# A change to a kernel

A Trainium2 kernel in raw Bass. Each change is traced through the code before it is run; then its result is given, and at the end why.

## The inputs

From the reference program:

~~~python
D_MODEL = 1024
BATCH = 1
SEQ = 256
DEPTH = 2
N_GROUPS = 4
GROUP_W = D_MODEL // N_GROUPS
EPS = 1e-6
MLSTM_HEADS = 4
MLSTM_DH = GROUP_W // MLSTM_HEADS
MLSTM_CONV = 4
MLSTM_CHUNK = 64
MLA_HEADS = 4
MLA_NOPE = 64
MLA_ROPE = 32
MLA_V = GROUP_W // MLA_HEADS
MLA_Q_RANK = 192
MLA_KV_RANK = 128
ROPE_BASE = 10000.0
Q_BLOCK = 128
GLA_HEADS = 4
GLA_DK = GROUP_W // (2 * GLA_HEADS)
GLA_DV = GROUP_W // GLA_HEADS
GLA_GATE_RANK = 16
GLA_TAU = 16.0
GLA_CHUNK = 64
CONV_CH = GROUP_W
CONV_WIDTH = 31
D_FF = 256 * ((8 * D_MODEL // 3 + 255) // 256)
N_EXPERTS = 8
TOP_K = 2
MOE_BLOCK = 256
N_DENSE = (DEPTH + 1) // 2
N_MOE = DEPTH // 2
IN_SPLITS = (
    2 * MLSTM_HEADS * MLSTM_DH,
    MLSTM_HEADS * MLSTM_DH,
    MLSTM_HEADS * MLSTM_DH,
    2 * MLSTM_HEADS,
    MLA_Q_RANK,
    MLA_KV_RANK,
    MLA_ROPE,
    GLA_HEADS * GLA_DK,
    GLA_HEADS * GLA_DK,
    GLA_HEADS * GLA_DV,
    GLA_HEADS * GLA_DV,
    GLA_GATE_RANK,
    2 * CONV_CH,
)
~~~

The reference program's inputs, by name, type and shape:

~~~text
x: float32 [1, 256, 1024]
positions: int32 [1, 256]
norm1_g: float32 [2, 1024]
w_in: float32 [2, 1024, 2680]
mlstm_conv_w: float32 [2, 4, 512]
mlstm_conv_b: float32 [2, 512]
mlstm_gate_b: float32 [2, 8]
mla_q_norm_g: float32 [2, 192]
mla_w_uq: float32 [2, 192, 384]
mla_kv_norm_g: float32 [2, 128]
mla_w_ukv: float32 [2, 128, 512]
gla_w_alpha: float32 [2, 16, 128]
gla_b_alpha: float32 [2, 128]
conv_w: float32 [2, 31, 256]
conv_b: float32 [2, 256]
conv_ln_g: float32 [2, 256]
conv_ln_b: float32 [2, 256]
fuse_g: float32 [2, 1024]
w_out: float32 [2, 1024, 1024]
norm2_g: float32 [2, 1024]
ffn_w_gate: float32 [1, 1024, 2816]
ffn_w_up: float32 [1, 1024, 2816]
ffn_w_down: float32 [1, 2816, 1024]
moe_router: float32 [1, 1024, 8]
moe_w_gate: float32 [1, 8, 1024, 2816]
moe_w_up: float32 [1, 8, 1024, 2816]
moe_w_down: float32 [1, 8, 2816, 1024]
final_norm_g: float32 [1024]
~~~

## The kernel

This version passes the check below. Parts that the changes do not touch are left out, as marked.

~~~python
import math
from contextlib import ExitStack
import numpy as np
import concourse.bass as bass
from concourse import mybir
F32 = mybir.dt.float32
F32R = mybir.dt.float32r
I32 = mybir.dt.int32
U32 = mybir.dt.uint32
ALU = mybir.AluOpType
ACT = mybir.ActivationFunctionType
AX_X = mybir.AxisListType.X
LN_EXP = "natural_log_exp_and_others"
P = 128
EPS = 1e-6
NEG = -1e30
PIECE = 2048
RING = 11
SPLIT = 3
# ... lines 20 to 54 left out
            order += [("d0", c - 1), ("d1", c - 1)]
    return order + [("d0", LAST)]
# ... lines 57 to 67 stand in the diff
SEGS = 11
SEG = 256
# ... lines 70 to 74 left out
    return 2 if j in HALF_JOBS else 3
def banks_of(j):
# ... lines 77 to 88 stand in the diff
    return early + LANDED * len(range(v, g_end, DEEP))
def product_end(c):
# ... lines 91 to 96 left out
    def done(self, ins):
        self.n += 1
        ins.then_inc(self.sem, 1)
    def wait(self, lag=0):
        if self.n > lag:
            self.eng.wait_ge(self.sem, self.n - lag)
def build(nc, x, positions, norm1_g, w_in, mlstm_conv_w, mlstm_conv_b, mlstm_gate_b,
# ... lines 104 to 107 left out
    DEPTH, D, _ = w_in.shape
    S = x.shape[1]
    TT = S // P
    KD = D // P
    HEADS = 4
# ... lines 113 to 122 left out
    assert N_FFN % RING == 0 and N_FFN % SPLIT == 0
    ctx = ExitStack()
    def sb(name, shape, dt=F32, where=ctx):
        return where.enter_context(nc.sbuf_tensor(name, shape, dt))
# ... lines 127 to 166 stand in the diff
        h = sb("h", [P, TT, D])
        ident = sb("ident", [P, P])
# ... lines 169 to 172 left out
        with ExitStack() as part:
# ... lines 174 to 190 left out
        before = sb("before", [P, P])
        cols = sb("cols", [P, 3, P])
        gate_b = sb("gate_b", [P, DEPTH, 8])
        with ExitStack() as part:
            ln_gb = sb("ln_gb", [P, 2, 256], F32, part)
        with ExitStack() as part:
            sel = sb("sel", [P, TT, P], F32, part)
# ... lines 198 to 203 stand in the diff
        ang = sb("ang", [P, 2, TT, 16])
        turn = sb("turn", [P, 2, TT, 16])
# ... lines 206 to 236 left out
        with ExitStack() as part:
            un = sb("un", [P, TT, D], F32, part)
            probs = un[:, :, :].rearrange("p t d -> p (t d)")
        with ExitStack() as part:
# ... lines 241 to 243 left out
            gx = sb("gx", [P, S], F32, part)
# ... lines 245 to 255 stand in the diff
            gsig = y[:, 0, 0:2 * S].rearrange("p (c n) -> p c n", c=2)
# ... lines 257 to 261 left out
            zl = sb("zl", [P, TT, 376], F32, part)
# ... lines 263 to 277 left out
        with ExitStack() as part:
# ... lines 279 to 283 left out
            zeros = sb("zeros", [P, D], F32, part)
        with ExitStack() as part:
            scaled = sb("scaled", [P, 512], F32, part)
            sb("pad_scaled", [P, 512], F32, part)
            fin_g = sb("fin_g", [P, D], F32, part)
            raw_slots = sb("raw_slots", [P, 2, PIECE], F32, part)
            norm_sq = sb("norm_sq", [P, D], F32, part)
# ... lines 291 to 296 stand in the diff
        uTl = sb("uTl", [P, KD, S], F32R)
        with ExitStack() as part:
# ... lines 299 to 320 left out
        with ExitStack() as part:
            low_raw = sb("low_raw", [P, SPLIT, PIECE], F32, part)
# ... lines 323 to 326 left out
        xrows_q = xrows[:, :].rearrange("p (j d) -> p j d", j=4)
# ... lines 328 to 333 left out
        bank = [ctx.enter_context(nc.psum_tensor(f"bank{i}", [P, 512], F32)) for i in range(8)]
# ... lines 335 to 360 left out
        for name in (
# ... lines 362 to 366 left out
                "grs_ready", "gv_ready", "masks_ready", "qconv_ready", "kconv_ready", "qk_sig", "qk_ready", "conv_done",
# ... lines 368 to 370 left out
                "gla_exp", "gla_qk", "x_ready", "s_ready", "dt_ready", "pt_ready", "num_ready",
                "y_m", "qT_tr", "kT_tr", "qT_ready", "kT_ready", "sc_ready", "smax_ready", "p_ready",
                "p_tr", "pT_ready", "pv_ready", "y_a", "ga_ready", "gs_ready", "go_ready",
# ... lines 374 to 380 stand in the diff
                "scat_ready", "added", "scaled_ready", "row_ready", "rows_written", "places_ready", "back_in", "out_ready", "end_moved",
                "act_chain", "dve_chain", "pool_chain"):
            sems[name] = ctx.enter_context(nc.semaphore(name))
        loaded = [ctx.enter_context(nc.semaphore(f"loaded{i}")) for i in range(N_LOADED)]
# ... lines 385 to 391 stand in the diff
        def col(i):
            return cols[:, i // P, i % P:i % P + 1]
# ... lines 394 to 399 stand in the diff
            return s["norm_tr"], steps_before(3 * l + 1) + 4
# ... lines 401 to 431 left out
        def banks_before(j):
            return CHUNKS + before_of(j, banks_of) if isinstance(j, int) else 3 * j + (CHUNKS + before_of(N_JOBS, banks_of) - 3 * N_JOBS)
        def ends_before(j):
            if isinstance(j, int):
# ... lines 436 to 438 left out
            return before_of(j, lambda m: 2 if m in HALF_JOBS else 3)
# ... lines 440 to 447 stand in the diff
                return [(0, 512, 2, P)] if b < 4 else [(0, P, 0, 64)]
# ... lines 449 to 455 left out
        def _(sp):
            def load(n, dst_src):
                if BEFORE_OF[n] is not None:
                    sp.wait_ge(s["low_ready"], BEFORE_OF[n] + 1)
                assert len(dst_src) == 2
                for dst, src in dst_src:
                    sp.dma_start(dst, src).then_inc(loaded[SLOT_OF[n]], 16)
# ... lines 463 to 482 left out
            def load_ffn(n0, l, wg, wu, wd):
                for i, (kind, c) in enumerate(FFN_ORDER):
                    n = n0 + i
                    if i == EARLY:
                        sp.wait_ge(*mixers_done(l))
# ... lines 488 to 503 left out
            for t in range(TT):
                sp.dma_start(h[:, t, :], x[0, t * P:(t + 1) * P, :]).then_inc(s[f"x{t}_in"], 16)
            for p in range(N_IN):
                if p == 4:
                    sp.wait_ge(s["rows_in"], 16 * 11)
# ... lines 509 to 516 left out
            def expert(e, j):
# ... lines 518 to 520 left out
                for p, (kind, i) in enumerate(MOE_ORDER):
                    g = N_FFN * j + p
                    if not isinstance(j, int):
                        if p >= RING:
                            sp.wait_ge(s["piece_used"], used_of(j, p - RING))
# ... lines 526 to 540 stand in the diff
                    else:
                        src = (wu if kind == "u" else wg)[:, 0, PIECE * i:PIECE * i + PIECE]
                    if isinstance(j, int) and g == N_JOBS * N_FFN - 1:
                        sp.dma_start(dst[:, 0:D], src[:, 0:D]).then_inc(moe_loaded[place_of(j, p)], 16)
                        sp.dma_start(dst[:, D:2 * D], src[:, D:2 * D]).then_inc(s["end_moved"], 16)
                    else:
                        sp.dma_start(dst, src).then_inc(moe_loaded[place_of(j, p)], 16)
# ... lines 548 to 550 left out
            sp.dma_start(fin_g[:, :], bc(final_norm_g.rearrange("(a d) -> a d", a=1), [P, D])).then_inc(s["fin_in"], 16)
            sp.wait_ge(s["jobs_ready"], 1)
            for j in range(1, E):
                expert(expert_of(j), j)
            sp.wait_ge(s["jobs_ready"], 2)
            n_over = sp.value_load(jobs_i[0:1, OVER:OVER + 1], min_val=0, max_val=OVER)
            with sp.If(n_over > 0):
                with sp.Fori(E, n_over + E) as j:
                    sp.wait_ge(s["piece_used"], used_of(j - 1, N_FFN - 1))
                    expert(sp.value_load(jobs_i[0:1, bass.ds(j - E, 1)], min_val=0, max_val=E - 1), j)
            sp.wait_ge(s["out_ready"], 2)
            sp.dma_start(out[0, 0:P, :], h[:, 0, :]).then_inc(s["end_moved"], 16)
            sp.wait_ge(s["out_ready"], 3)
            sp.dma_start(out[0, P:2 * P, 512:D], h[:, 1, 512:D]).then_inc(s["end_moved"], 16)
            sp.wait_ge(s["end_moved"], 16 * 4)
        @block.gpsimd
        def _(pool):
# ... lines 568 to 597 left out
            rows = lambda i, n: stage[i:i + n, 0, :]
# ... lines 599 to 611 left out
            for l in range(DEPTH):
                pool.dma_start(gate_b[:, l, :], bc(mlstm_gate_b[l:l + 1, :], [P, 8])).then_inc(s["gateb_in"], 16)
# ... lines 614 to 643 left out
            for l in range(DEPTH):
# ... lines 645 to 678 left out
                    angles()
                split_low("a")
# ... lines 681 to 686 stand in the diff
                    pool.dma_start(ln_gb[:, i, :], bc(src[l:l + 1, :], [P, 256])).then_inc(s["ln_in"], 16)
                pool.wait_ge(s["gla_cum"], l + 1)
                split_low("mk")
                pool.wait_ge(s["mcum_ready"], 2 * l + 1)
                pool.tensor_tensor(cumf[:, :], mrun[:, :], cumf[:, :], ALU.add).then_inc(s["mcum_ready"], 1)
# ... lines 692 to 699 left out
                for i, op in ((0, ALU.subtract), (1, ALU.add)):
                    out_ = slice(64 + 16 * i, 80 + 16 * i)
                    pool.tensor_tensor(qtok[:, :, :, out_], rt[:, 2 * i, :, 0:4, :], rt[:, 2 * i + 1, :, 0:4, :], op)
                    last = pool.tensor_tensor(ktok[:, :, :, out_], bc(rt[:, 2 * i, :, 4:5, :], [P, TT, HEADS, 16]),
                                              bc(rt[:, 2 * i + 1, :, 4:5, :], [P, TT, HEADS, 16]), op)
                last.then_inc(s["rot_ready"], 1)
                split_low("gqk")
                split_low("rg0")
# ... lines 708 to 717 stand in the diff
                for i, part in enumerate((q[:, 0:P], q[:, P:S], k[:, 0:P], k[:, 0:P], k[:, P:S])):
                    last = pool.tensor_tensor(gE[:, i, :], gE[:, i, :], part, ALU.mult)
                last.then_inc(s["gla_qk"], 1)
                pool.wait_ge(s["qk_sig"], l + 1)
                pool.tensor_tensor(qkc[:, :, :], qkc[:, :, :], qksg[:, :, :], ALU.mult).then_inc(s["qk_ready"], 1)
# ... lines 723 to 730 left out
                pool.wait_ge(s["y_c"], l + 1)
# ... lines 732 to 735 left out
                if l == 0:
                    pool.wait_ge(*mixers_done(0))
                    chain.done(pool.memset(zeros[:, :], 0.0))
                    chain.wait()
# ... lines 740 to 768 stand in the diff
                pool.dma_start(by_row[t, :, :, :], turned).then_inc(s["rows_written"], 16)
# ... lines 770 to 809 left out
            def gather_rows(n):
                if n > 1:
                    pool.wait_ge(s["xT_tr"], n - 1)
                else:
                    pool.wait_ge(s["first_T"], 2)
# ... lines 815 to 833 left out
            for i in range(2 * TT):
                if i == 0:
                    pool.wait_ge(s["rows_written"], TABLED + 16 * scatters_before(E - 1))
                    pool.wait_ge(s["xT_tr"], E - 1)
                else:
                    pool.wait_ge(s["h_ready"], 12 + i)
                pool.dma_start(back[:, :], by_tile[i // 2, :, i % 2, :]).then_inc(s["back_in"], 16)
        @block.scalar
        def _(act):
            chain = Chain(act, s["act_chain"])
            def split_high(n, width=PIECE):
                act.wait_ge(loaded[SLOT_OF[n]], 32 * FILL_OF[n])
                if n >= SPLIT:
                    act.wait_ge(s["piece_used"], n - SPLIT + 1)
                act.activation(high[:, n % SPLIT, 0:width], slot(n)[:, 0:width], ACT.Copy).then_inc(s["high_ready"], 1)
            def tile_rstd(t, k=None, squares=un, halves=False):
                if halves:
                    for i in range(2):
                        act.wait_ge(s["h_ready"], 4 * k + 2 * t + i + 1)
# ... lines 853 to 857 left out
                else:
                    if k is not None:
                        act.wait_ge(s["h_ready"], 4 * k + 2 * t + 2)
# ... lines 861 to 870 left out
            def tile_gains(k, first, t, banks, steps=range(4)):
                for g in steps:
                    act.wait_ge(s["norm_tr"], steps_before(k) + 4 * t + g + 1)
                    for i in range(2):
                        kd = 2 * g + i
# ... lines 876 to 878 left out
            def gains_of(k, first, at, g, b):
                act.wait_ge(s["norm_tr"], steps_before(k) + at + 1)
                for i in range(2):
                    kd = 2 * g + i
                    last = act.activation(uTh[:, kd, :], bank[b][:, i * S:(i + 1) * S], ACT.Copy, scale=col(first + kd))
                last.then_inc(s["uth_ready"], 1)
            def normalize_group(l, at):
                g = FUSE_ORDER[at]
# ... lines 887 to 893 stand in the diff
                chain.wait()
# ... lines 895 to 923 left out
            for l in range(DEPTH):
# ... lines 925 to 931 left out
                if l:
# ... lines 933 to 940 left out
                    act.wait_ge(s["piece_used"], n - SPLIT + 1)
                    act.activation(high[:, n % SPLIT, 0:PIECE // 2], slot(n)[:, 0:PIECE // 2], ACT.Copy).then_inc(s["b_half"], 1)
                    tile_gains(3 * l, NORM1 + KD * l, 1, START_BANKS[l])
                    act.activation(high[:, n % SPLIT, PIECE // 2:], slot(n)[:, PIECE // 2:], ACT.Copy).then_inc(s["high_ready"], 1)
# ... lines 945 to 968 left out
                act.activation(zl[:, 0, :], bank[PAIR_BANKS["l"][0]][:, 0:376], ACT.Copy).then_inc(s["zl_ready"], 1)
                used("l1")
                act.activation(zl[:, 1, :], bank[PAIR_BANKS["l"][1]][:, 0:376], ACT.Copy).then_inc(s["zl_ready"], 1)
# ... lines 972 to 1032 left out
                act.activation(gE[:, 3:5, :].rearrange("p a n -> p (a n)"), b16[:, :], ACT.Exp,
                               bias=gref[:, 1, 1:2], scale=-1.0 / 16).then_inc(s["gla_exp"], 1)
                for i in range(2):
                    act.wait_ge(s["qT_tr"], 2 * l + i + 1)
# ... lines 1037 to 1046 left out
                act.activation(negm[0:4, :], mrun[:, :], ACT.Copy, scale=-1.0).then_inc(s["negm_ready"], 1)
                act.wait_ge(s["mcol_tr"], l + 1)
                act.activation(mcol[:, 0:8], bank[4][:, 0:8], ACT.Copy)
                act.activation(mcol[:, 8:16], bank[4][:, 8:16], ACT.Exp, scale=-1.0).then_inc(s["mcol_ready"], 1)
                split_in("rg1")
                def decay(hd):
# ... lines 1053 to 1055 left out
                    act.activation(dec[:, hd, 256:384], xb[:, 256:384], ACT.Exp,
                                   bias=mcol[:, 4 + hd:5 + hd]).then_inc(s["dt_ready"], 1)
# ... lines 1058 to 1075 left out
                def probs_out(i):
                    act.wait_ge(s["p_tr"], 3 * l + i + 1)
# ... lines 1078 to 1085 left out
                act.activation(qksg[:, :, :], qkc[:, :, :], ACT.Sigmoid).then_inc(s["qk_sig"], 1)
# ... lines 1087 to 1101 left out
                act.activation(bst[:, :, 1], bst[:, :, 0], ACT.Exp, scale=-0.5).then_inc(s["conf_rstd"], 1)
# ... lines 1103 to 1112 left out
                act.activation(cacc[:, :, :], ctok[:, :, :], ACT.Sigmoid).then_inc(s["conf_sig"], 1)
# ... lines 1114 to 1116 left out
                act.wait_ge(s["go_ready"], l + 1)
# ... lines 1118 to 1123 left out
                act.activation(grd[:, :, :], gls[:, :, :], ACT.Exp, scale=-0.5).then_inc(s["grd_ready"], 1)
# ... lines 1125 to 1147 left out
            act.activation(ones_r[:, :], ones[:, 0:P], ACT.Copy).then_inc(s["route_consts"], 1)
# ... lines 1149 to 1155 left out
            last.then_inc(s["egap_ready"], 1)
            act.preload_act_table(ACT.Silu)
            def results(n):
# ... lines 1159 to 1162 left out
                if j in HALF_JOBS:
                    for i in range(2):
                        at = slice(i * 256, (i + 1) * 256)
                        act.activation(yrows[:, at], bank[ACC_BANKS[0]][:, at], ACT.Copy, scale=twin_w[:, j:j + 1]).then_inc(s["row_ready"], 1)
# ... lines 1167 to 1170 left out
            def silu_bank(j, b, last):
# ... lines 1172 to 1175 left out
                for lo, hi, n, rows in bank_parts(j, b):
                    done = act.activation(by_block(act_out[0:rows, 512 * b + lo:512 * b + hi], n),
                                          by_column(bank[b][0:rows, lo:hi], n), ACT.Silu)
                done.then_inc(s["silu_ready"], 1)
            def hidden_out(j, b):
                act.wait_ge(s["hid_tr"], banks_before(j) + (b + 1))
# ... lines 1182 to 1187 stand in the diff
                act.activation(wslot[:, :], weights, ACT.Copy).then_inc(s["selT_ready"], 1)
# ... lines 1189 to 1195 left out
            def half(j, kind="plain"):
                if kind == "over":
                    act.preload_act_table(ACT.Silu)
                    act.wait_ge(s["added"], 4 * j - 4 * (E - 1))
                    for t in range(TT):
                        act.dma_start(over_x[:, t, :], tokens_d.rearrange("(t p) d -> t p d", t=TT)[t, :, :]).then_inc(moe_loaded[DEEP - 2], 16)
                    act.wait_ge(s["gath_ready"], j - (E - 1))
                    for q in range(2):
# ... lines 1204 to 1210 stand in the diff
                for b in range(3):
                    silu_bank(j, b, 2)
# ... lines 1213 to 1216 left out
            def finish(n):
                act.preload_act_table_set(LN_EXP)
# ... lines 1219 to 1225 stand in the diff
                act.wait_ge(s["added"], 4 * n_jobs - (4 * E - 1 - i))
                at = slice(half * 512, (half + 1) * 512)
                chain.done(act.activation(squares[:, t, at], h[:, t, at], ACT.Square, accum_out=ss[:, t, half:half + 1]))
                chain.wait()
                if half == 0:
                    chain.done(act.activation(ss[:, t, 0:1], ss[:, t, 0:1], ACT.Copy, scale=1.0 / D, bias=EPS))
                else:
                    chain.done(act.activation(lnv[:, t, 0:1], ss[:, t, 1:2], ACT.Ln, bias=ss[:, t, 0:1], scale=1.0 / D))
# ... lines 1234 to 1241 left out
        def _(dve):
            chain = Chain(dve, s["dve_chain"])
            def split_low(n, width=PIECE):
                dve.wait_ge(s["high_ready"], n + 1)
                to = low[:, n % SPLIT, :]
                dve.tensor_tensor(to[:, 0:width], slot(n)[:, 0:width],
                                  high[:, n % SPLIT, 0:width].bitcast(F32), ALU.subtract).then_inc(s["low_ready"], 1)
            def normalize(l, t):
                dve.wait_ge(s["rstd_ready"], 4 * l + t + 1)
                for i in range(2):
                    at = slice(i * 512, (i + 1) * 512)
                    dve.tensor_scalar(un[:, t, at], h[:, t, at], rstd[:, t, 0:1], None, ALU.mult).then_inc(s["un_ready"], 1)
            def tile_gains(k, first, t, banks, steps=range(4)):
                for g in steps:
                    dve.wait_ge(s["uth_ready"], steps_before(k) + 4 * t + g + 1)
                    for i in range(2):
                        kd = 2 * g + i
# ... lines 1259 to 1263 left out
            def gains_of(k, first, at, g, b):
                dve.wait_ge(s["uth_ready"], steps_before(k) + at + 1)
                for i in range(2):
                    kd = 2 * g + i
# ... lines 1268 to 1271 left out
            def ffn(n0, scale, start):
# ... lines 1273 to 1277 left out
                for c in range(CHUNKS):
# ... lines 1279 to 1293 left out
                    last.then_inc(s["hTl_ready"], 1)
            def add_half(t, half, b, sem, value):
                dve.wait_ge(s[sem], value)
                dst = h[:, t, half * 512:(half + 1) * 512]
                dve.tensor_tensor(dst, bank[b][:, :], dst, ALU.add).then_inc(s["h_ready"], 1)
# ... lines 1299 to 1302 left out
            for l in range(DEPTH):
# ... lines 1304 to 1328 left out
                if l:
                    dve.wait_ge(s["moe_in"], 16)
                    dve.tensor_tensor(router[:, :, :], router[:, :, :], bc(cols[:, 0, NORM2 + KD:NORM2 + 2 * KD].unsqueeze(2), [P, KD, E]),
                                      ALU.mult).then_inc(s["router_ready"], 1)
                if l == 0:
                    split_in("l1")
                if l:
# ... lines 1336 to 1339 left out
                    dve.tensor_tensor(low[:, n % SPLIT, PIECE // 2:], slot(n)[:, PIECE // 2:],
                                      high[:, n % SPLIT, PIECE // 2:].bitcast(F32), ALU.subtract).then_inc(s["low_ready"], 1)
# ... lines 1342 to 1379 left out
                dve.tensor_tensor(gb[:, :, :], zl[:, :, 0:8], bc(gate_b[:, l:l + 1, :], [P, TT, 8]), ALU.add).then_inc(s["gates_in"], 1)
# ... lines 1381 to 1473 left out
                dve.tensor_tensor(y[:, :, 768:1024], ctok[:, :, :], cacc[:, :, :], ALU.mult).then_inc(s["y_c"], 1)
# ... lines 1475 to 1523 left out
            def logits_out(t):
                dve.wait_ge(s["logit_mm"], t + 1)
                dve.tensor_copy(logitsT[:, t, :], bank[LOGITS_BANKS[t]][0:E, 0:P]).then_inc(s["lt_ready"], 1)
            def route(t):
                dve.wait_ge(s["logit_ready"], t + 1)
# ... lines 1529 to 1538 left out
                dve.tensor_tensor(routed[:, t, :], oh[:, t, 0, :], oh[:, t, 1, :], ALU.add).then_inc(s["routed_ready"], 1)
# ... lines 1540 to 1560 left out
            def route_weights():
                dve.wait_ge(s["over_ready"], 1)
                dve.wait_ge(s["egap_ready"], 1)
# ... lines 1564 to 1679 left out
            def tokens_turned(n):
                dve.wait_ge(s["tokens_in"], 16 * before_of(n + 1, chunks_of) - 16 * chunks_of(0) + SLOTTED)
# ... lines 1682 to 1689 stand in the diff
                    dve.wait_ge(s["bank_done"], ends_before(j) + (last + b + 1))
                else:
                    dve.wait_ge(s["piece_used"], used_of(j, 2 * SEGS - 1))
                for lo, hi, n, rows in bank_parts(j, b):
                    part = by_block(act_out[0:rows, 512 * b + lo:512 * b + hi], n)
                    done = dve.tensor_tensor(part, by_column(bank[b][0:rows, lo:hi], n), part, ALU.mult)
                done.then_inc(s["hid_ready"], 1)
            def finish(n):
                dve.wait_ge(s["h_ready"], 12 + 2 * TT)
                dve.wait_ge(s["selT_ready"], n - (E - 1))
                dve.wait_ge(s["piece_used"], N_FFN * n + MOE0)
                dve.tensor_scalar(yrows[64:P, 0:512], bank[ACC_BANKS[0]][64:P, :], wslot[64:P, :], None, ALU.mult).then_inc(s["yl_ready"], 1)
# ... lines 1702 to 1706 left out
            def add_back(i):
                dve.wait_ge(s["back_in"], 16 * (i + 1))
                dve.tensor_tensor(h[:, i // 2, :], back[:, :], h[:, i // 2, :], ALU.add).then_inc(s["h_ready"], 1)
# ... lines 1710 to 1716 left out
            def half(j, kind="plain"):
                if kind == "over":
                    dve.wait_ge(s["selT_tr"], j - (E - 1))
                    select(j)
# ... lines 1721 to 1727 stand in the diff
                else:
                    tokens_turned(j + 1)
# ... lines 1730 to 1736 stand in the diff
            slot_places()
            job_loads()
# ... lines 1739 to 1758 left out
        def _(pe):
# ... lines 1760 to 1782 left out
            def product(dst, terms):
                for i, ((ah, al), (bh, bl)) in enumerate(terms):
                    first, final = i == 0, i == len(terms) - 1
# ... lines 1786 to 1793 left out
            def ffn(n0, first_half, last_half):
                def products(kind, c, ts=range(TT)):
# ... lines 1796 to 1798 left out
                    for t in ts:
# ... lines 1800 to 1802 left out
                        for k in range(4):
                            kd = 4 * kh + k
# ... lines 1805 to 1811 left out
                def down(c, half_of, ts=range(TT), fs=(0, 1)):
                    n = n0 + FFN_AT[(f"d{half_of}", c)]
                    pe.wait_ge(s["hTl_ready"], c + 1)
# ... lines 1815 to 1847 left out
                for c in range(1, CHUNKS):
                    if c < LAST:
# ... lines 1850 to 1855 left out
                        pe.wait_ge(s["hTl_ready"], c)
# ... lines 1857 to 1879 left out
            for l in range(DEPTH):
# ... lines 1881 to 2094 left out
                last.then_inc(s["pv_ready"], 1)
# ... lines 2096 to 2106 left out
                pe.wait_ge(s["qk_ready"], l + 1)
# ... lines 2108 to 2122 left out
                last.then_inc(s["go_ready"], 1)
# ... lines 2124 to 2134 left out
                last.then_inc(s["num_ready"], 1)
# ... lines 2136 to 2148 left out
                    tile_transposes(2, 0, h, "h_ready", 0, SPLIT_BANKS)
                    out_half(3, 1)
                    ffn(DENSE0,
                        first_half=lambda: tile_transposes(2, 1, h, "h_ready", 0, SPLIT_BANKS),
                        last_half=lambda: tile_transposes(3, 0, un, "un_ready", 4, START_BANKS[1]))
                else:
                    def spin(n):
                        pe.wait_ge(s["route_consts"], 1)
# ... lines 2157 to 2160 left out
                    def route_transposes(t):
                        for i, b in enumerate(ROUTE_BANKS[t]):
                            pe.wait_ge(s["h_ready"], 8 + 2 * t + i + 1)
# ... lines 2164 to 2167 left out
                    def logits(t):
# ... lines 2169 to 2175 left out
                        last.then_inc(s["logit_mm"], 1)
                    def logits_transpose(t):
                        b = LOGITT_BANKS[t]
                        pe.wait_ge(s["lt_ready"], t + 1)
                        claim(b, "routed_ready", t + 1)
                        pe.transpose(bank[b][:, 0:E], logitsT[:, t, :], ident[0:E, 0:E]).then_inc(s["logit_ready"], 1)
                    pe.wait_ge(s["router_ready"], 1)
# ... lines 2183 to 2191 left out
            pe.wait_ge(s["route_consts"], 1)
            pe.wait_ge(s["routed_ready"], 1)
# ... lines 2194 to 2197 left out
            pe.wait_ge(s["routed_ready"], 2)
            pe.matmul(bank[2][:, E:2 * E], before_r[:, :], routed[:, 1, :], start=False, stop=True).then_inc(s["rank_ready"], 1)
            claim(4, "over_ready", 1)
            for t in range(TT):
# ... lines 2202 to 2215 stand in the diff
                pe.wait_ge(s["sel_ready"], n - (E - 3))
                pe.wait_ge(moe_loaded[DEEP - 2], 32 * n + (landed_before(DEEP - 2, N_JOBS * N_FFN) - 32 * (E - 1)))
                for half in range(2):
                    for t in range(TT):
                        last = pe.matmul(bank[5 + half][:, :], sel[:, t, :], over_x[:, t, half * 512:(half + 1) * 512],
                                         start=(t == 0), stop=(t == TT - 1))
                last.then_inc(s["gath_ready"], 1)
            def gathered_transposes(n):
# ... lines 2224 to 2226 left out
                last.then_inc(s["xT_tr"], 1)
            def finish(n):
# ... lines 2229 to 2231 left out
                for t, n_half in LAST_ORDER:
                    rows = slice(64 * n_half, 64 * n_half + 64)
                    o = bank[SCATTER_BANKS[2 * t + n_half]][:, :]
                    pe.matmul(o, selT[rows, t, :], yrows[rows, 0:512], start=True, stop=True).then_inc(s["scat_ready"], 1)
# ... lines 2236 to 2247 left out
            def gates(j, kind, whole):
                x, nb = x_of(j), 5 if whole else 3
                for i in range(SEGS):
# ... lines 2251 to 2253 left out
                    for f in range(8 * i, 8 * i + 8):
# ... lines 2255 to 2257 left out
                        first, final = k == 0, k == KD - 1
# ... lines 2259 to 2285 left out
            def hidden_transposes(j, b):
                pe.wait_ge(s["hid_ready"], banks_before(j) + (b + 1))
                hi, rows = bank_parts(j, b)[-1][1], bank_parts(j, b)[-1][3]
# ... lines 2289 to 2291 left out
            def down(j, i, whole, in_two=False):
# ... lines 2293 to 2295 left out
                for part in range(2):
                    first, final = i == 0 and part == 0, i == SEGS - 1 and part == 1
# ... lines 2298 to 2317 left out
            def big(j):
                if j:
                    pe.wait_ge(s["xT_tr"], j)
                else:
                    pe.wait_ge(s["x_act"], 1)
                    pe.wait_ge(s["x_dve"], 1)
# ... lines 2324 to 2333 left out
            def half(j, kind="plain"):
                if kind == "over":
# ... lines 2336 to 2339 left out
                    pe.wait_ge(s["x_act"], j - (E - 2))
                    pe.wait_ge(s["x_dve"], j - (E - 2))
                else:
                    pe.wait_ge(s["xT_tr"], j)
# ... lines 2344 to 2375 left out
~~~

## The check

Each version is built for the chip and then run in the instruction-level simulator with its race detector on. The run must end, and the outputs must be finite and agree with the reference within bounds. A version can fail by a data race, a semaphore race, a deadlock, NaN or inf, wrong values, a read of memory that it has not written, or a refusal by the build. The simulator fills memory that was never written with NaN and refuses most reads of bytes that still belong to an earlier tile.

## Change 1, to the kernel above

~~~diff
--- before.py
+++ after.py
@@ -57,11 +57,10 @@
 FFN_ORDER = ffn_pieces()
 FFN_AT = {key: n for n, key in enumerate(FFN_ORDER)}
 DENSE_SLOTS = [2, 3, 4, 5, 6, 7, 8, 9, 10, 0, 1]
-MOE_SLOTS = [4, 0, 1, 2, 3, 6, 7, 8, 9, 10, 5]
+MOE_SLOTS = [9, 10, 4, 5, 0, 8, 7, 1, 6, 2, 3]
 SLOT_OF = ([5, 6, 7, 0, 1, 2, 3, 4, 0, 1, 2, 3, 4, 0, 1] + [DENSE_SLOTS[i % RING] for i in range(N_FFN)]
            + [5, 6, 7, 2, 3, 4, 0, 1, 2, 3, 4, 0, 1, 2, 3] + [MOE_SLOTS[i % RING] for i in range(N_FFN)])
 EARLY = 3
-MOE_EARLY = 5
 FILL_OF = [SLOT_OF[:n + 1].count(v) for n, v in enumerate(SLOT_OF)]
 BEFORE_OF = [max([m for m in range(n) if SLOT_OF[m] == v], default=None) for n, v in enumerate(SLOT_OF)]
 assert len(FFN_ORDER) == N_FFN
@@ -77,12 +76,12 @@
     return 3 if j in HALF_JOBS else 5
 def before_of(j, count):
     return sum(count(m) for m in range(j))
-DEEP = 16
+DEEP = 17
 N_JOBS = 8
 EARLY_LOADS = ("x0_in", "x1_in", "norm1_in")
 N_LOADED = DEEP - len(EARLY_LOADS)
 OVER_TOTAL = LANDED * (N_FFN // RING)
-RING_PLACE = [0, 1, 2, 3, 4, 5, 6, 7, 8, 9, 14, 15, 11, 12, 13, 10]
+RING_PLACE = [0, 1, 2, 16, 3, 4, 5, 6, 7, 8, 9, 14, 15, 10, 11, 12, 13]
 def landed_before(v, g_end):
     at = RING_PLACE[v]
     early = 32 * SLOT_OF[:-N_FFN].count(MOE_SLOTS[at]) if at < RING else 16 if at >= N_LOADED else 0
@@ -127,40 +126,31 @@
     with ctx:
         with ExitStack() as part:
             sb("ring_0_to_4", [P, 5, PIECE], F32, part)
-            ckvT = sb("ckvT", [P, S], F32, part)
-            cqT = sb("cqT", [P, 2, S], F32, part)
-            ctok = cqT[:, :, :]
-            with ExitStack() as rows:
-                moe_g = sb("moe_g", [P, D], F32, rows)
-            qtok = sb("qtok", [P, TT, 4, 96], F32, part)
-            ktok = sb("ktok", [P, TT, 4, 96], F32, part)
-            rin = sb("rin", [P, TT, 5, 32], F32, part)
-            rt = sb("rt", [P, 4, TT, 5, 16], F32, part)
-            dec = sb("dec", [P, 4, 384], F32, part)
-            gS = sb("gS", [P, 4, 3, P], F32, part)
+            with ExitStack() as first:
+                ckvT = sb("ckvT", [P, S], F32, first)
+                rin = sb("rin", [P, TT, 5, 32], F32, first)
+                rt = sb("rt", [P, 4, TT, 5, 16], F32, first)
+            probT = sb("probT", [P, 3, 4, P], F32, part)
             vm = sb("vm", [P, TT, 256], F32, part)
-            gE = sb("gE", [P, 5, P], F32, part)
-            cumf = sb("cumf", [4, S], F32, part)
-            aj = sb("aj", [4, S], F32, part)
-            mrun = sb("mrun", [4, S], F32, part)
-            negm = sb("negm", [P, S], F32R, part)
-            qksg = sb("qksg", [P, 4, S], F32, part)
-            junk = sb("junk", [P, 256], F32, part)
-            gref = sb("gref", [P, 2, 2], F32, part)
-            smax = sb("smax", [P, TT, 4], F32, part)
-            psums = sb("psums", [P, TT, 4], F32, part)
-            mcol = sb("mcol", [P, 16], F32, part)
-            mden = sb("mden", [P, TT, 4], F32, part)
-            gss = sb("gss", [P, TT, 4], F32, part)
-            gls = sb("gls", [P, TT, 4], F32, part)
-            grd = sb("grd", [P, TT, 4], F32, part)
-            bst = sb("bst", [P, TT, 6], F32, part)
-            bag = sb("bag", [P, TT, 2], F32, part)
             with ExitStack() as scores:
                 qT = sb("qT", [96, 4, S], F32, scores)
                 kT = sb("kT", [96, 4, S], F32, scores)
-            probT = sb("probT", [P, 3, 4, P], F32, part)
+            gS = sb("gS", [P, 4, 3, P], F32, part)
             osq = sb("osq", [P, TT, 4, 64], F32, part)
+            with ExitStack() as tokens:
+                qtok = sb("qtok", [P, TT, 4, 96], F32, tokens)
+                ktok = sb("ktok", [P, TT, 4, 96], F32, tokens)
+            dec = sb("dec", [P, 4, 384], F32, part)
+            cqT = sb("cqT", [P, 2, S], F32, part)
+            ctok = cqT[:, :, :]
+            gE = sb("gE", [P, 5, P], F32, part)
+            junk = sb("junk", [P, 256], F32, part)
+            with ExitStack() as gates:
+                cumf = sb("cumf", [4, S], F32, gates)
+                aj = sb("aj", [4, S], F32, gates)
+                mrun = sb("mrun", [4, S], F32, gates)
+                negm = sb("negm", [P, S], F32R, gates)
+            qksg = sb("qksg", [P, 4, S], F32, part)
         with ExitStack() as part:
             ring_r = sb("ring_r", [P, RING, PIECE], F32R, part)
         ring = sb("ring", [P, RING, PIECE])
@@ -198,6 +188,17 @@
             selT = sb("selT", [P, TT, P], F32, part)
         ctx.enter_context(nc.sbuf_tensor("keep_ln", [P, 2, 256], F32))
         router = sb("router", [P, KD, E])
+        gains = sb("gains", [P, KD])
+        gref = sb("gref", [P, 2, 2])
+        smax = sb("smax", [P, TT, 4])
+        psums = sb("psums", [P, TT, 4])
+        mcol = sb("mcol", [P, 16])
+        mden = sb("mden", [P, TT, 4])
+        gss = sb("gss", [P, TT, 4])
+        gls = sb("gls", [P, TT, 4])
+        grd = sb("grd", [P, TT, 4])
+        bst = sb("bst", [P, TT, 6])
+        bag = sb("bag", [P, TT, 2])
         invf = sb("invf", [P, 16])
         pos_i = sb("pos_i", [P, TT], I32)
         pos_f = sb("pos_f", [P, TT])
@@ -245,11 +246,9 @@
             gmn2 = sb("gmn2", [P, S], F32, part)
             b16 = gx
         with ExitStack() as part:
-            yrows = sb("yrows", [P, D], F32, part)
-            back = sb("back", [P, D], F32, part)
-            xrows = back
+            over_x = sb("over_x", [P, TT, D], F32, part)
         with ExitStack() as part:
-            over_x = sb("over_x", [P, TT, D], F32, part)
+            un_slot = sb("un_slot", [P, PIECE], F32, part)
         keep_un = ctx.enter_context(nc.sbuf_tensor("keep_un", [P, TT, D], F32))
         with ExitStack() as part:
             y = sb("y", [P, TT, D], F32, part)
@@ -291,6 +290,10 @@
             size_f = 4 * (1024 + 1024 + 4096 + 1024 - 96)
         ctx.enter_context(nc.sbuf_tensor("keep_b", [P, max(size_b, size_f) // 4 + 96], F32))
         with ExitStack() as part:
+            with ExitStack() as rows:
+                yrows = sb("yrows", [P, D], F32, rows)
+                back = sb("back", [P, D], F32, rows)
+                xrows = back
             u32 = sb("u32", [P, KD, S], F32, part)
             spare = sb("spare", [P, KD, S], F32, part)
         uTh = sb("uTh", [P, KD, S], F32R)
@@ -374,7 +377,7 @@
                 "osq_ready", "gss_ready", "grd_ready", "y_g", "conf_tr", "bn_ready", "conf_rstd",
                 "conf_n", "conf_ln", "conf_sig", "y_c", "out_half",
                                 "silu_ready", "hid_ready", "hid_tr", "hTh_ready",
-                "hTl_ready", "logit_ready", "router_ready", "route_consts", "logit_mm", "lt_ready", "hg_ready", "first_T", "x_act", "x_dve", "egap_ready", "routed_ready",
+                "hTl_ready", "logit_ready", "router_ready", "route_consts", "logit_mm", "lt_ready", "first_T", "x_act", "x_dve", "egap_ready", "routed_ready",
                 "rank_ready", "jobs_ready", "key_copied", "u32_act", "u32_dve", "over_ready", "group_ready", "xs_ready", "tokens_in", "xT_tr", "sel_ready", "selT_tr", "wcol_ready",
                 "bank_done", "fin_in",
                 "gath_ready", "selT_ready", "yh_ready", "yl_ready",
@@ -385,7 +388,7 @@
         s = sems
         in_place = lambda parts: [parts[at] for at in RING_PLACE]
         moe_loaded = [loaded[v] for v in MOE_SLOTS] + loaded[RING:] + [s[name] for name in EARLY_LOADS]
-        moe_slots = [ring[:, v, :] for v in MOE_SLOTS] + [low_raw[:, i, :] for i in range(SPLIT)] + [raw_slots[:, i, :] for i in range(2)]
+        moe_slots = [ring[:, v, :] for v in MOE_SLOTS] + [low_raw[:, i, :] for i in range(SPLIT)] + [raw_slots[:, i, :] for i in range(2)] + [un_slot[:, :]]
         moe_loaded, moe_slots = in_place(moe_loaded), in_place(moe_slots)
         def bc(ap, shape):
             return ap.to_broadcast(shape)
@@ -394,6 +397,10 @@
         NORM2, FUSE, CONVB, MCONVB, MCONVW, GLAB, KVG, QG1, QG2 = 16, 32, 48, 52, 60, 92, 94, 96, 98
         CONVW = P
         NORM1 = 2 * P
+        SLOT_FREED = {5: (("pv_ready", DEPTH),),
+                      8: (("ga_ready", HEADS * DEPTH), ("qk_ready", DEPTH)),
+                      7: (("num_ready", DEPTH), ("y_c", DEPTH)),
+                      6: (("go_ready", DEPTH), ("y_g", DEPTH))}
         def slot(n):
             return ring[:, SLOT_OF[n], :]
         def mixers_done(l):
@@ -440,8 +447,8 @@
         def scatters_before(j):
             return before_of(j, lambda m: 1 if m in HALF_JOBS else 3)
         def x_of(j):
-            if not isinstance(j, int) or j == 0:
-                return u32[:, :, 0:P]
+            if not isinstance(j, int):
+                return spare[:, :, 0:P]
             return xT if j % 2 else spare[:, :, 0:P]
         def bank_parts(j, b):
             if isinstance(j, int) and j not in HALF_JOBS:
@@ -526,15 +533,15 @@
                     elif g >= DEEP:
                         sp.wait_ge(s["piece_used"], MOE0 + g - DEEP + 1)
                     elif RING_PLACE[g] < RING:
-                        if g == MOE_EARLY:
-                            sp.wait_ge(*mixers_done(1))
-                        elif MOE_SLOTS[RING_PLACE[g]] == 5:
-                            sp.wait_ge(s["hg_ready"], 2 * TT)
+                        for freed, count in SLOT_FREED.get(MOE_SLOTS[RING_PLACE[g]], ()):
+                            sp.wait_ge(s[freed], count)
                         sp.wait_ge(s["low_ready"], BEFORE_OF[MOE0 + RING_PLACE[g]] + 1)
                     elif RING_PLACE[g] < RING + SPLIT:
                         sp.wait_ge(s["piece_used"], MOE0 - SPLIT + RING_PLACE[g] - RING + 1)
+                    elif RING_PLACE[g] < RING + SPLIT + 2:
+                        sp.wait_ge(*mixers_done(1))
                     else:
-                        sp.wait_ge(*mixers_done(1))
+                        sp.wait_ge(s["p_tr"], 3 * DEPTH)
                     dst = moe_slot(j, p)
                     if kind == "d":
                         src = wd[256 * i:256 * i + 256, :].rearrange("(p s) n -> p (s n)", s=2)
@@ -681,6 +688,7 @@
                 split_low("mq")
                 if l == 0:
                     pool.dma_start(router[:, :, :], moe_router[0].rearrange("(k p) e -> p k e", p=P)).then_inc(s["moe_in"], 16)
+                    pool.dma_start(gains[:, :], norm2_g[DEPTH - 1].rearrange("(p k) -> p k", p=P)).then_inc(s["moe_in"], 16)
                 else:
                     pool.wait_ge(s["conf_ln"], l)
                 for i, src in enumerate((conv_ln_g, conv_ln_b)):
@@ -708,10 +716,6 @@
                 split_low("rg1")
                 split_low("vo0")
                 split_low("vo1")
-                if l:
-                    pool.wait_ge(s["qT_tr"], 4)
-                    pool.wait_ge(s["kT_tr"], 4)
-                    pool.dma_start(moe_g[:, :], bc(norm2_g[DEPTH - 1:DEPTH, :], [P, D])).then_inc(s["moe_in"], 16)
                 pool.wait_ge(s["gla_exp"], l + 1)
                 pool.wait_ge(s["gqk_ready"], l + 1)
                 q, k = gqk[:, 0, :], gqk[:, 1, :]
@@ -740,29 +744,21 @@
                     for i in range(4):
                         pool.dma_start(rows_d[i * P:(i + 1) * P, :], zeros[:, :]).then_inc(s["rows_written"], 16)
                     pool.dma_start(slots_d.rearrange("(p e) c -> p (e c)", e=E), zeros[:, :]).then_inc(s["rows_written"], 16)
-            pool.wait_ge(s["moe_in"], 32)
             pool.wait_ge(*mixers_done(1))
             for j in range(E):
                 pool.memset(job_at[:, j:j + 1], float(JOB_AT[j]))
                 last = pool.memset(job_cap[:, j:j + 1], 32.0 * chunks_of(j))
             last.then_inc(s["consts"], 1)
-            for t in range(TT):
-                for i in range(2):
-                    pool.wait_ge(s["h_ready"], 8 + 2 * t + i + 1)
-                    at = slice(i * 512, (i + 1) * 512)
-                    by_k = lambda ap: ap.rearrange("q (p k) -> q k p", k=KD)
-                    pool.tensor_tensor(un[:, t, :].rearrange("q (k p) -> q k p", k=KD)[:, :, 64 * i:64 * i + 64],
-                                       by_k(h[:, t, at]), by_k(moe_g[:, at]), ALU.mult).then_inc(s["hg_ready"], 1)
             by_row = tokens_d.rearrange("(t p) (b c) -> t p b c", t=TT, c=P)
             for t, turned in enumerate((xT, table)):
-                pool.wait_ge(s["hg_ready"], 2 * t + 2)
+                pool.wait_ge(s["h_ready"], 8 + 2 * t + 2)
                 pool.wait_ge(s["rstd_ready"], 6 + t + 1)
                 if t == 0:
                     pool.wait_ge(s["piece_used"], MOE0)
                 else:
                     pool.wait_ge(s["logit_mm"], TT)
                 quads = turned.rearrange("p (q b) (k c) -> p b q k c", b=2, c=32)
-                feats = un[:, t, :].rearrange("p (b k q c) -> p b q k c", b=2, k=4, q=4)
+                feats = h[:, t, :].rearrange("p (q c b k) -> p b q k c", q=4, c=32, b=2)
                 for b in range(2):
                     chain.done(pool.tensor_scalar(quads[:, b], feats[:, b], rstd[:, t, 0:1], None, ALU.mult))
                 chain.wait()
@@ -887,7 +883,7 @@
                 act.wait_ge(s[FUSE_DONE[at]], l + 1)
                 for t in range(TT):
                     chain.wait()
-                    chain.done(act.activation(junk[:, :], y[:, t, g * 256:(g + 1) * 256],
+                    chain.done(act.activation(zl[:, 0, 0:256], y[:, t, g * 256:(g + 1) * 256],
                                               ACT.Square, accum_out=ss[:, t, g:g + 1]))
                 chain.wait()
                 chain.done(act.activation(lnv[:, :, g:g + 1], ss[:, :, g:g + 1], ACT.Ln, bias=epst[:, :], scale=1.0 / 256))
@@ -1182,6 +1178,10 @@
                 hi, rows = bank_parts(j, b)[-1][1], bank_parts(j, b)[-1][3]
                 act.activation(hidT[:, 4 * b:4 * b + hi // P, 0:rows], bank[b][:, 0:hi // P * rows].rearrange("p (f n) -> p f n", n=rows),
                                ACT.Copy).then_inc(s["hTh_ready"], 1)
+            def x_out(x, n):
+                for k in range(4):
+                    last = act.activation(x[:, k, 0:n], bank[5][:, k * n:(k + 1) * n], ACT.Copy, scale=gains[:, k:k + 1])
+                last.then_inc(s["x_act"], 1)
             def own_slots(j, weights):
                 act.wait_ge(s["selT_tr"], j - (E - 2))
                 act.activation(selT[:, :, :], bank[OWN_BANK][:, 0:2 * P].rearrange("p (t n) -> p t n", t=TT), ACT.Copy)
@@ -1204,7 +1204,7 @@
                         last = act.activation(by_quad[:, q], bank[5][:, q * 256:(q + 1) * 256].rearrange("p (b k c) -> p b k c", b=2, k=4), ACT.Copy)
                     last.then_inc(s["xs_ready"], 1)
                     act.wait_ge(s["xT_tr"], j)
-                    act.activation(x_of(j)[:, 0:4, :], bank[5][:, :].rearrange("p (k n) -> p k n", k=4), ACT.Copy).then_inc(s["x_act"], 1)
+                    x_out(x_of(j), P)
                     own_slots(j, bank[OWN_BANK][:, 2 * P:2 * P + 1])
                 else:
                     results(j)
@@ -1219,7 +1219,8 @@
                 act.wait_ge(s["piece_used"], N_FFN * n + MOE0)
                 act.activation(yrows[0:64, 0:512], bank[ACC_BANKS[0]][0:64, :], ACT.Copy, scale=wslot[0:64, :]).then_inc(s["yh_ready"], 1)
             act.wait_ge(s["first_T"], 1)
-            act.activation(x_of(0)[:, 0:4, 0:96], bank[5][:, 0:384].rearrange("p (k n) -> p k n", k=4), ACT.Copy).then_inc(s["x_act"], 1)
+            act.wait_ge(s["moe_in"], 32)
+            x_out(x_of(0), 96)
             n_jobs = jobs(act, big, half, finish)
             squares = u32[:, :, :].rearrange("p (t k) n -> p t (k n)", t=TT)
             for i, (t, half) in enumerate(LAST_ORDER):
@@ -1682,8 +1683,13 @@
                 if n > 1:
                     dve.wait_ge(s["piece_used"], used_of(n - 2, 2 * SEGS - 1))
                 r = chunks_of(n)
-                dve.transpose(x_of(n)[:, :, 0:32 * r].rearrange("p k (j n) -> p j k n", j=r),
-                              xrows_q[:, 0:r, :].rearrange("p j (k n) -> p j k n", k=KD)).then_inc(s["xT_tr"], 1)
+                x = x_of(n)[:, :, 0:32 * r]
+                chain.done(dve.transpose(x.rearrange("p k (j n) -> p j k n", j=r), xrows_q[:, 0:r, :].rearrange("p j (k n) -> p j k n", k=KD)))
+                chain.wait()
+                dve.tensor_tensor(x, x, bc(gains[:, :].unsqueeze(2), [P, KD, 32 * r]), ALU.mult).then_inc(s["xT_tr"], 1)
+            def x_out(x, n):
+                dve.tensor_tensor(x[:, 4:8, 0:n], bank[6][:, 0:4 * n].rearrange("p (k n) -> p k n", k=4),
+                                  bc(gains[:, 4:8].unsqueeze(2), [P, 4, n]), ALU.mult).then_inc(s["x_dve"], 1)
             def gated(j, b, last):
                 dve.wait_ge(s["silu_ready"], banks_before(j) + (b + 1))
                 if b < last:
@@ -1721,7 +1727,7 @@
                     dve.tensor_copy(wcol[:, :], wts[:, :, column(j)].rearrange("p t a -> p (t a)")).then_inc(s["wcol_ready"], 1)
                     tokens_out(j)
                     dve.wait_ge(s["xT_tr"], j)
-                    dve.tensor_copy(x_of(j)[:, 4:8, :], bank[6][:, :].rearrange("p (k n) -> p k n", k=4)).then_inc(s["x_dve"], 1)
+                    x_out(x_of(j), P)
                 elif kind == "last":
                     for i in range(2 * TT):
                         add_back(i)
@@ -1730,7 +1736,8 @@
                 for b in range(3):
                     gated(j, b, 2)
             dve.wait_ge(s["first_T"], 2)
-            dve.tensor_copy(x_of(0)[:, 4:8, 0:96], bank[6][:, 0:384].rearrange("p (k n) -> p k n", k=4)).then_inc(s["x_dve"], 1)
+            dve.wait_ge(s["moe_in"], 32)
+            x_out(x_of(0), 96)
             route_weights()
             load_order()
             job_names()
@@ -2202,14 +2209,15 @@
                 last = pe.matmul(bank[4][:, 0:E], ones_r[:, :], routed[:, t, :], start=(t == 0), stop=(t == TT - 1))
             last.then_inc(s["rank_ready"], 1)
             spin(3)
-            pe.wait_ge(s["hg_ready"], 2 * TT)
+            pe.wait_ge(s["h_ready"], 12)
+            by_k = h[:, :, :].rearrange("q t (p k) -> q t k p", k=KD)
             pe.wait_ge(s["sel_ready"], 1)
             for i, (b, out_) in enumerate(((5, "x_act"), (6, "x_dve"))):
                 claim(b, out_, 1)
                 for k in range(4):
                     kd = 4 * i + k
                     for t in range(TT):
-                        last = pe.matmul(bank[b][:, k * 96:(k + 1) * 96], un[:, t, kd * P:(kd + 1) * P], sel[:, t, 0:96],
+                        last = pe.matmul(bank[b][:, k * 96:(k + 1) * 96], by_k[:, t, kd, :], sel[:, t, 0:96],
                                          start=(t == 0), stop=(t == TT - 1))
                 last.then_inc(s["first_T"], 1)
             def gather(n):
~~~

### Trace

1. Hunks in order.
   - MOE_SLOTS is permuted and MOE_EARLY removed. DEEP goes 16 to 17, and RING_PLACE gains place 16.
   - The ring_0_to_4 scratch area is repacked. Small tensors move out to permanent space, moe_g goes, and gains [P, 8] is added.
   - yrows/back move from the over_x area into the u32 area. un_slot is placed over un.
   - hg_ready is removed, and moe_slots gets un_slot.
   - SLOT_FREED gates early loads, and x_of(0) and x_of(dynamic) become spare.
   - Pool issues the gains DMA on moe_in at l == 0, right after the router DMA. The moe_g DMA, the wait for 32 and the h*g products are removed.
   - The token table is built from h. The squares of normalize_group go to zl.
   - ACT and DVE x_out apply gains, and tokens_turned multiplies by them. The PE gather reads h directly.

2. Ring places. The new RING_PLACE holds 0, 1, 2, 16, 3..9, 14, 15, 10..13, which is 17 distinct entries. moe_slots has 11 + 3 + 2 + 1 = 17 entries. N_LOADED = 17 - 3 = 14, so moe_loaded has 11 + 3 + 3 = 17. MOE_SLOTS is a permutation of 0..10. In landed_before, places at or above 14 get 16 for the x/norm1 semaphores, and place 16 takes norm1_in. The counts agree.

3. Packing, in columns of 2048 after ring 0..4.
   - Slot 5: ckvT/rin/rt use 1216, reused by probT at 1536; vm 512 brings it to 2048.
   - Slot 6: qT + kT use 2048, reused by gS 1536 + osq 512.
   - Slot 7: qtok + ktok use 1536, reused by dec 1536; cqT adds 512.
   - Slot 8: gE 640 + junk 256 + gate scratch 1024, reused by qksg 1024, ends at 1920.
   - The SLOT_FREED keys match: 5 on pv_ready, 6 on go_ready and y_g, 7 on num_ready and y_c, 8 on ga_ready and qk_ready. Several readers inside the layer stand in left-out lines, so those lifetimes stay open.

4. Feature order. `gains` takes norm2_g by "(p k) -> p k", so gains[p, k] = g[8p + k]. The old un held feature 8p + k at column 128k + p. The new PE operand `by_k[:, t, kd, :]` reads h at 8p + kd, giving the same order. The token view "(q c b k)" with k = 4 gives feature 8(32q + c) + 4b + k, which is p = 32q + c and kd = 4b + k. That equals the old "(b k q c)". For kd = 0, 3 and 7 the gain columns are 0, 3 and 7; ACT handles 0..3 and DVE 4..7. Values close.

5. Operand legality. ACT uses a [P, 1] scale with Copy, a form already used with col(). DVE multiplies one PSUM input with one SBUF input, within the PSUM page's limit of one PSUM tensor input. Pool reads h and rstd in SBUF only. PE takes fp32 h and sel from SBUF. These close.

6. Ordering of h. PE waits `h_ready` 12, which is 8 + 2*2 halves. Pool waits 10 and then 12. Each covers the tile read.

7. moe_in, producers. In layer 0 Pool issues
   `pool.dma_start(router...).then_inc(s["moe_in"], 16)` and at once
   `pool.dma_start(gains...).then_inc(s["moe_in"], 16)`.
   No wait stands between them, so both are in flight on one semaphore, going from 0 to 32.

8. moe_in, consumers. ACT and DVE wait for 32 before x_out, and both transfers are then complete. One earlier consumer is unchanged: under `if l:` DVE does `dve.wait_ge(s["moe_in"], 16)` and then multiplies `router` in place. Can 16 be met without the router DMA? The Trainium skill on DMA says each of the 16 engines posts its own +1. It also says that with two DMAs sharing a semaphore, a wait for the first one's count can be filled partly by the second's increments. For instance, 9 increments from router and 7 from gains make 16 while seven shares of router have not landed. Queue order does not help, since the same page says DMAs through one engine are not a completion order.

9. Was this so before? The second moe_in DMA was moe_g, issued in layer 1 after `qT_tr` 4 and `kT_tr` 4. DVE reaches its wait for 16 near the start of layer 1, before its gate addition on zl, so at that wait only the router DMA could normally be counted. The change moves the second producer a layer earlier and leaves the threshold at 16.

10. Does something else order the gains DMA before that DVE wait? A printed wait on moe_in for 32 exists only at the two x_out calls. Layer 0's completion passes through Pool's later instructions, but issuing a DMA is not completing it. The printed lines of Pool's progress show no edge from the DMA's increments. In practice both land long before layer 1, so the values would be right. The printed lines still do not establish the order.

11. yrows and u32. yrows (1024) and back (1024) end before u32 (2048) is placed, so u32 starts at yrows. Final `squares` is u32, so squares[:, 0, 0:512] is yrows[:, 0:512]. ACT writes it after `added` reaches 4*n_jobs - (4E - 1 - i), which is 1 for i = 0 and n_jobs = E. PE still has scatter matmuls reading `yrows[rows, 0:512]` for later i. LAST_ORDER and DVE's scatter waits are left out. Half 0 of tile 0 must precede its half 1, as bias takes ss[:, t, 0:1], so it sits at i <= 2 and at least one later scatter matmul remains. Unless DVE waits for all scatters first, this is a data race, but it is met at the end of the kernel.

12. un_slot and over_x share memory. A conflict would matter only if overflow jobs run, and place_of is left out. Its first use waits `p_tr` 3*DEPTH, after the last transposes of probs. Other late writers of un are in lines left out.

13. Ranking. The moe_in wait comes at the start of layer 1, runs on every input and is exposed by printed lines. The yrows/squares overlap comes last and partly depends on left-out waits. The forecast is a semaphore race at DVE's wait for moe_in 16, with a data race as the next candidate.

Verdict before the run: it fails with a semaphore race (chance of passing: 13 in 100).

### Result

The version failed with a data race.

~~~text
RaceCondition: Single-core race (core 0)
WRITE(u32) without proper synchronization with prior op READ(yrows) which is PE instruction #7171, but this WRITE is only synchronized with PE instructions through #7168.
Prior Instruction I-12475 :  PE Matmult out=[dt.float32@bank3_set:[[512, 128], [1, 512]]] in=[dt.float32@yrows_set+65536:[[1024, 64], [1, 512]], dt.float32@selT_set+16512:[[256, 64], [1, 128]]] start_tensor_calc=True stop_tensor_calc=True tile_size=(64, 128) tile_position=(64, 0)  update:S[scat_ready]++1
Current Instruction I-3275 : ACT Activation wait:S[added]>=R[Activation_tmp_3272] out=[dt.float32@u32_set:[[2048, 128], [1, 512]], dt.float32@ss_set:[[8, 128], [1, 1]]] in=[dt.float32@h_set:[[2048, 128], [1, 512]], 0, 1, 0] func=ActivationFunctionType.Square  update:S[act_chain]++1
~~~

## Trying a fix

Step 11 found this: ACT's Square (I-3275) writes `squares`, a `u32` view over `yrows`, while PE #7171 reads it and ACT is synchronized only through #7168. `over_x` is dead then and fits. Steps 7 to 9's `moe_in` 16 is mended too, since two DMAs feed it.

~~~diff
--- before.py
+++ after.py
@@ -1223,5 +1223,5 @@
             x_out(x_of(0), 96)
             n_jobs = jobs(act, big, half, finish)
-            squares = u32[:, :, :].rearrange("p (t k) n -> p t (k n)", t=TT)
+            squares = over_x
             for i, (t, half) in enumerate(LAST_ORDER):
                 act.wait_ge(s["added"], 4 * n_jobs - (4 * E - 1 - i))
@@ -1329,5 +1329,5 @@
                 chain.done(dve.memset(vaug[:, :, :, DH:DH + 1], 1.0))
                 if l:
-                    dve.wait_ge(s["moe_in"], 16)
+                    dve.wait_ge(s["moe_in"], 32)
                     dve.tensor_tensor(router[:, :, :], router[:, :, :], bc(cols[:, 0, NORM2 + KD:NORM2 + 2 * KD].unsqueeze(2), [P, KD, E]),
                                       ALU.mult).then_inc(s["router_ready"], 1)
~~~

`over_x` has the [P, TT, D] shape and shares no bytes with `yrows` or `back`. PE reads `over_x` and `un_slot` before its first final scatter, so the `added` wait orders those reads and their loads before the squares. The count of 32 is reached by two DMAs issued in layer 0, so it cannot deadlock. The remaining risk is a left-out late use of the `un` bytes, or another end-of-kernel fault hidden by this one. Chance of passing: 84 in 100.

The patched version passed the check.

The run confirms the `over_x` patch: the squares no longer lie over `yrows`, and the change keeps its new layout, in which `yrows` and `back` still share bytes with `u32`. That `over_x` and `un_slot` have no late reader rests partly on left-out lines. It was not run on a chip. The `moe_in` count of 32 was not tested alone, and the failing run went past the old 16 with no report there. It orders DVE after both loads, which may be more than the check asks for.

## Why change 1 failed

A write through an alias of a buffer must be ordered after the buffer's last read. The rule comes from the code and the message, and the Trainium skill's architecture page calls unsynchronised concurrent access a real hazard. Before the change `yrows` lay in the region that it shared with `over_x`, under `un` and disjoint from `u32`, so the same `squares` line was safe. A chip could scatter squares in place of results; no chip run is shown.

The trace in hindsight. Step 11 found the overlap and the right write, but step 13 ranked it below the `moe_in` wait because it comes last and rests partly on left-out waits. The printed ACT threshold already pointed to the race: `4 * n_jobs - (4 * E - 1 - i)` starts at 1 when `n_jobs` is `E` and rises by one per trip, so ACT may start after the first of four additions. It does not show by itself which scatter matmuls DVE had waited for; the message shows that the last one was not covered.

Step 13 drew the forecast from steps 8 to 10. It took the lack of a printed ordering edge for a race that the check would report. The failing version kept both `moe_in` DMAs and the wait for 16, and its run passed that wait in layer 1 and stopped only at the end, on the data race. What made the checker accept the wait is not printed. The patched version waits for 32, so its pass says nothing about 16. The partial-count hazard that the DMA page describes for two DMAs in flight on one semaphore is not settled for a chip by either run.

To carry over. When a buffer is moved under another's address, list every use of the new neighbour and check that its writes are ordered after the last reader of the moved buffer. Here the wait covered one scatter matmul of four.
